# A change to a kernel

A Trainium2 kernel in raw Bass. Each change is traced through the code before it is run; then its result is given, and at the end why.

## The inputs

From the reference program:

~~~python
D_MODEL = 1024
BATCH = 1
SEQ = 256
DEPTH = 2
N_HEADS = 8
HEAD_DIM = 128
N_KV_HEADS = 2
ROPE_FRACTION_DIV = 4
ROPE_THETA = 500000.0
IDX_HEADS = 8
IDX_DIM = 64
TOPK_MAX = 256
Q_BLOCK = 128
CONF_WIDTH = D_MODEL
CONF_KERNEL = 31
SC_WIDTH = D_MODEL
SC_KERNEL = 3
FFN_DIM = 2816
FFN_KERNEL = 3
N_BRANCH = 3
NORM_EPS = 1e-6
Q_COLS = N_HEADS * HEAD_DIM
KV_COLS = N_KV_HEADS * HEAD_DIM
IQ_COLS = IDX_HEADS * IDX_DIM
IK_COLS = IDX_DIM
IW_COLS = IDX_HEADS
A_COLS = 2 * CONF_WIDTH
C_COLS = 3 * SC_WIDTH
G_COLS = N_BRANCH * D_MODEL
_IN_SIZES = (Q_COLS, KV_COLS, KV_COLS, IQ_COLS, IK_COLS, IW_COLS, A_COLS, C_COLS, G_COLS)
N_IN = sum(_IN_SIZES)
IN_SPLITS = tuple(sum(_IN_SIZES[:i + 1]) for i in range(len(_IN_SIZES) - 1))
CTX_LEN = 256
GRID_W = 64
HEAD_DIM_2 = D_MODEL // 16
N_FOURIER_GROUPS = 4
N_NA_HEADS = 4
N_GLA_HEADS = 4
N_GQA_HEADS = 4
N_GQA_KV_HEADS = 2
GQA_GROUP = N_GQA_HEADS // N_GQA_KV_HEADS
GLA_DK = HEAD_DIM_2 // 2
GLA_DV = HEAD_DIM_2
def setup_inputs(seed=0):
    out = dict(first_inputs(seed))
    for name, value in second_inputs(seed + 1).items():
        if name != "x":
            out[name + "_2"] = value
    return out
def setup_inputs(seed=0):
    import zlib
    import numpy as np
    out = dict(_drawn_inputs(seed))
    spreads = {}
    factors = {'q_norm_g': 6.402,
     'k_norm_g': 6.369,
     'conf_conv_b': 4.947,
     'conf_ln_b': 8.0,
     'ffn_conv_b': 4.998,
     'ctx_2': 2.877,
     'b_mod_2': 3.529,
     'na_q_norm_2': 8.0,
     'na_k_norm_2': 8.0,
     'na_rpb_2': 64.0,
     'gla_w_gate_f_2': 4.95,
     'gla_b_gate_f_2': 8.0,
     'gla_w_gate_b_2': 5.601,
     'gla_b_gate_b_2': 8.0,
     'gla_norm_2': 6.219,
     'gqa_q_norm_2': 8.0,
     'gqa_k_norm_2': 8.0}
    for name, (base, spread) in spreads.items():
        noise = np.random.default_rng([zlib.crc32(name.encode()), seed]).standard_normal(out[name].shape)
        drawn = base * np.exp(spread * noise) if base else spread * noise
        out[name] = jnp.asarray(drawn.astype(out[name].dtype))
    for name, factor in factors.items():
        out[name] = (out[name] * factor).astype(out[name].dtype)
    return out
~~~

## The kernel

This version passes the check below. Parts that the changes do not touch are left out, as marked.

~~~python
from contextlib import ExitStack
import numpy as np
import concourse.bass as bass
from concourse import mybir
from concourse.alu_op_type import AluOpType as ALU
ACT = mybir.ActivationFunctionType
F32 = mybir.dt.float32
I32 = mybir.dt.int32
AX_X = mybir.AxisListType.X
P = 128
D = 1024
KT = D // P
S = 256
TT = S // P
DEPTH = 2
HEADS, KV_HEADS, HD = 8, 2, 128
IDX_HEADS, IDX_DIM, TOP_K = 8, 64, 64
CONV_K, SC_K, FFN_K = 31, 3, 3
FFN = 2816
FT = FFN // P
# ... lines 21 to 26 left out
TAKEN = -3.0e38
BANKS = 8
PACK = 12
BANK = 512
SLOTS = 4
GROUPS = ((0, 12), (12, 22))
PROD = 7
WIDE_FIRST = (0, 1, 4, 2, 5, 3, 6)
INDEX_ORDER = (4, 0, 1, 2, 3)
# ... lines 36 to 44 stand in the diff
ARENA = 25064
SLOT = 3072
_w = [HEADS * HD, KV_HEADS * HD, KV_HEADS * HD, IDX_HEADS * IDX_DIM, IDX_DIM, IDX_HEADS, 2 * D, 3 * D, 3 * D]
Q0, K0, V0, IQ0, IK0, IW0, A0, C0, G0 = np.cumsum([0] + _w)[:-1].tolist()
_w2 = [256, 256, 256, 256, 128, 128, 256, 256, 16, 16, 256, 128, 128]
F20, NQ0, NK0, NV0, GQ0, GK0, GV0, GR0, GF0, GB0, AQ0, AK0, AV0 = np.cumsum([0] + _w2)[:-1].tolist()
P1 = {}
_at = 0
for _n, _c in (("norm1", KT), ("norm2", KT), ("qg", 1), ("kg", 1), ("conf_w", KT * CONV_K), ("conf_b", KT),
               ("ln_g", KT), ("ln_b", KT), ("sc_w", KT * SC_K), ("ffn_w", 2 * FT * FFN_K), ("ffn_b", 2 * FT)):
# ... lines 55 to 73 left out
def shape_constants():
# ... lines 75 to 122 left out
    two = lambda m: np.kron(np.eye(2), m)
    c["dft_d"] = np.concatenate([two(np.cos(a)), two(np.sin(a))], axis=1) / np.sqrt(S * HD2)
# ... lines 125 to 131 left out
PIECE_PACKS = ((0, 12), (24, 30))
PIECE_LIST = [c for lo, hi in PIECE_PACKS for c in range(lo, hi)]
ROW_TURNS = (range(24, 48), range(24, 48), range(60, 72))
ROW_LATE = 2
TURNS_AT = {(0, 1): (0,), (1, 0): (1, 2)}
def pack_of(c):
    return [lo <= c < hi for lo, hi in PIECE_PACKS].index(True)
class Plan:
    def __init__(self):
# ... lines 141 to 147 left out
        self.halves = {}
# ... lines 149 to 151 left out
        self.held = set()
# ... lines 153 to 159 left out
    def job(self, *name, chunk=None, on=None):
        self.number[name] = len(self.number)
        if on is not None:
            self.place.append(self.place[self.number[on]])
        else:
            b = self.next_bank % self.ring
            while b in self.held:
                b = (b + 1) % self.ring
            self.place.append((b, self.uses[b]))
            self.uses[b] += 1
            self.next_bank = b + 1
        if chunk is not None:
            if chunk not in self.last_job:
                self.chunks.append(chunk)
            self.last_job[chunk] = self.number[name]
    def hold(self, *name):
        self.held.add(self.place[self.number[name]][0])
    def release(self, *name):
        self.held.discard(self.place[self.number[name]][0])
    def load_early(self, chunk):
        self.chunks.append(chunk)
        self.last_job[chunk] = None
    def half_part(self, name, order):
# ... lines 183 to 190 stand in the diff
def column_turn(p, n, to=EARLY_STEPS):
    for _ in range(n):
        if p.columns < to:
            p.step("modv", 0, p.columns // 2, p.columns % 2)
            p.columns += 1
            if p.columns == EARLY_STEPS:
                p.step("mod_b", 0, 0, 1)
            elif p.columns == COLUMN_STEPS:
                p.step("mod_b", 0, 1, 3)
# ... lines 200 to 207 left out
def mod_turn(p):
    if p.packed < len(PIECE_PACKS) and p.pieces > PIECE_LIST.index(PIECE_PACKS[p.packed][1] - 1):
# ... lines 210 to 227 left out
def plan_first(p, l):
# ... lines 229 to 240 left out
    for i in range(nqk + 2):
        if i < nqk:
            p.step("qk", l, i)
            p.job("qk", l, i, chunk=("qk", l, i // 2))
# ... lines 245 to 247 left out
        if i >= nqk:
            p.step("v", l, i - nqk)
            p.job("v", l, i - nqk, chunk=("v", l))
        if 2 <= i and i % 2:
            p.step("qrot", l, i // 2 - 1)
    for n in range(6):
        if n < 5:
            i = INDEX_ORDER[n]
            p.step("iq", l, n, i)
            p.job("iq", l, n, chunk=("iq", l, i // 2))
# ... lines 258 to 261 left out
    for i in range(KT):
        p.step("a", l, i)
        p.job("agate", l, i, chunk=("a", l, i))
        p.job("aval", l, i, chunk=("a", l, i))
# ... lines 266 to 385 left out
def plan_second(p, l):
# ... lines 387 to 412 left out
        for g, (lo, hi) in enumerate(GROUPS):
# ... lines 414 to 447 left out
    order = [6, 4, 5, 0, 1, 2, 3]
# ... lines 449 to 496 left out
    def gla_scores(s, one, two, three=None):
# ... lines 498 to 638 left out
def build(nc, a, out):
    plan = Plan()
    for l in range(DEPTH):
        plan_first(plan, l)
    plan.late = True
    for l in range(DEPTH):
        plan_second(plan, l)
    job = plan.number
    steps = plan.steps
    with ExitStack() as ctx:
        def sb(name, cols):
            return ctx.enter_context(nc.sbuf_tensor(name, [P, cols], F32))
        def sem(name):
            return ctx.enter_context(nc.semaphore(name))
        psum = ctx.enter_context(nc.psum_tensor("psum", [P, BANKS, BANK], F32))
# ... lines 654 to 698 left out
        wide = arena[:, 0:FT * 2 * S]
        act1 = wide[:, 0:FT * S].rearrange("p (k t) -> p k t", k=FT)
# ... lines 701 to 739 left out
        half_copy1 = c(2, 2, HALF), c(2, 2, HALF)
# ... lines 741 to 756 left out
        assert c.at <= FT * 2 * S
        c = Carve(after_norm)
        wide_copy = c(2, 2, S), c(2, 2, S)
# ... lines 760 to 764 left out
        acth = c(FT, S)
        ah_t1, ah_t3, ah_t4 = c(FT // 2, HALF), c(FT // 2, HALF), c(FT // 2, HALF)
        assert c.at <= FT * 2 * S
        hh_t1, hh_t3, hh_t4 = h_t1[:, :, 0:HALF], h_t3[:, :, 0:HALF], h_t4[:, :, 0:HALF]
        half_copy = wide_copy[0][:, :, :, 0:HALF], wide_copy[1][:, :, :, 0:HALF]
        half_lead, half_low = wide_lead[:, :, 0:S], wide_low[:, 0:HALF]
# ... lines 771 to 781 left out
        assert c.at <= FT * 2 * S
# ... lines 783 to 814 left out
        product_done = sem("product_done")
        bank_free = [sem(f"bank{b}_free") for b in range(BANKS)]
        loaded = [sem(f"slot{s}_loaded") for s in range(SLOTS)]
        x_in, x_in2, ones_in = sem("x_in"), sem("x_in2"), sem("ones_in")
        par_in, inputs_in, gate_w_in = sem("par_in"), sem("inputs_in"), sem("gate_w_in")
        norm_inverse = sem("norm_inverse")
        context_in = sem("context_in")
        bias_in = sem("bias_in")
        small_ready = sem("small_ready")
        c_in, c_ready = sem("c_in"), sem("c_ready")
        late_cleared, late_ready = sem("late_cleared"), sem("late_ready")
        rows_in = [sem("rows0_in"), sem("rows1_in")]
        c_rows_in, c_rows_ready, row_summed, late_consts_in = (sem("c_rows_in"), sem("c_rows_ready"), sem("row_summed"),
                                                               sem("late_consts_in"))
        scalar_step, vector_step = sem("scalar_step"), sem("vector_step")
        x_squared, h_ready = sem("x_squared"), sem("h_ready")
        qk_normed, qk_roped, idx_roped, idx_summed = sem("qk_normed"), sem("qk_roped"), sem("idx_roped"), sem("idx_summed")
        conv_done, centered, c_squared, ln_scaled, conf_ready = (sem("conv_done"), sem("centered"), sem("c_squared"),
# ... lines 833 to 839 stand in the diff
        mod_taken, mod_moved = sem("mod_taken"), sem("mod_moved")
        x2_squared, x2_scaled, h2_ready = sem("x2_squared"), sem("x2_scaled"), sem("h2_ready")
        z_ready = sem("z_ready")
        n_normed, n_roped = sem("n_normed"), sem("n_roped")
        gate_abs, gate_log, decay_log = sem("gate_abs"), sem("gate_log"), sem("decay_log")
        exponents, decays, decayed = sem("exponents"), sem("decays"), sem("decayed")
        gla_ready = sem("gla_ready")
        bias_ready = sem("bias_ready")
        wsum_ready, hsum_ready = sem("wsum_ready"), sem("hsum_ready")
        max2_ready, p2_normed = sem("max2_ready"), sem("p2_normed")
        half_copied, half_silu = sem("half_copied"), sem("half_silu")
        half_asum, half_added = sem("half_asum"), sem("half_added")
        out_done = sem("out_done")
        def bank_of(j):
            return plan.place[j][0]
        def bank(j):
            return psum[:, bank_of(j), :]
        def freed(j):
            return plan.place[j][1] + 1
        def produced(eng, j):
            eng.wait_ge(product_done, j + 1)
# ... lines 861 to 866 left out
        def pieces(name):
            kind, l = name[:2]
            cols = []
            if kind in ("qk", "v", "iq", "a", "c", "g"):
# ... lines 871 to 884 left out
                src = [(w, c0, n) for c0, n in cols]
            elif kind in ("sc_out", "att_out", "conf_out", "wo", "out"):
                w = {"sc_out": "w_sc_out", "att_out": "w_attn_out", "conf_out": "w_conf_out", "wo": "w_o",
                     "out": "w_out_2"}[kind]
                src = [(rows(a[w][l]), 256 * name[2], 256)]
            elif kind == "up":
                w = rows(a["w_up"][l])
                src = [(w, P * name[2], P), (w, FFN + P * name[2], P)]
            elif kind == "uph" and name[2] == FIRST:
                w = rows(a["w_up"][l])
                src = [(w, P * name[3], P), (w, FFN + P * name[3], P)]
            elif kind == "mod":
                src = [(rows(a["w_mod_late"]), 256 * name[2], 256)]
            elif kind == "uph":
                n = name[2] + 1
                src = [(rows(a[f"ffn{n}_w1_2"][l]), P * name[3], P), (rows(a[f"ffn{n}_w3_2"][l]), P * name[3], P)]
            elif kind == "downh":
                lo, hi = GROUPS[name[3]]
                w = a["w_down"] if name[2] == FIRST else a[f"ffn{name[2] + 1}_w2_2"]
                src = [(rows(w[l])[:, lo:hi, :], 2 * P * name[4], 2 * P)]
                return hi - lo, 2 * P, src
            elif kind == "w2":
# ... lines 907 to 910 left out
                src = [(w, c0, n) for c0, n in cols]
            return KT, sum(n for _, _, n in src), src
        slot_of, ready_at = {}, {}
        total = [0] * SLOTS
        for n, name in enumerate(plan.chunks):
# ... lines 916 to 918 left out
        def weights(name):
            kt, width, _ = pieces(name)
            return slots[:, slot_of[name], 0:kt * width].rearrange("p (k c) -> p k c", k=kt)
        part_names = list(plan.parts)
# ... lines 923 to 933 left out
        def weight_sums(name):
            n = KT // 2 if name[0] == "uph" else pieces(name)[0] // 2
            e = plan.parts[name] % 2
            if name[0] == "uph" and name[2] == FIRST:
                buf = up_wsum[:, first_names.index(name) % 3, :]
            else:
                buf = wsum1[:, 1 - e, 0:4 * n * P] if name[2] == FIRST else wsum[:, e, 0:4 * n * P]
            return buf.rearrange("p (s m c) -> p s m c", s=4, m=n)
        def wide(name):
            return name[1:3] in ((0, 0), (0, 1), (1, 0))
        def width(name):
            return S if wide(name) else HALF
        def half_order(name):
# ... lines 947 to 952 stand in the diff
            eng.wait_ge(half_copied, 4 * plan.halves[name] + half_copies(name).index(q) + 1)
        def copy_of(name, q):
# ... lines 955 to 960 stand in the diff
        def val_of(name):
            return half_val1[:, plan.halves[name] % 2, :]
        def low_of(name):
            if name[0] == "uph" and name[2] == FIRST:
                return val_of(name)[:, HALF:S]
            return wide_low if wide(name) else half_low1 if name[2] == FIRST else half_low
        def group_tile(name, i):
            return i - GROUPS[i >= GROUPS[0][1]][0] if wide(name) else i
        down_names = [name for name in plan.halves if name[0] == "downh"]
        up_names = [name for name in plan.halves if name[0] == "uph" and name[2] != FIRST]
        first_names = [name for name in plan.halves if name[0] == "uph" and name[2] == FIRST]
        def top_added(name):
            return down_names.index(name) + 1
        def x_tile_added(eng, l, w, i):
            name = ("downh", l, w, len(GROUPS) - 1, i // 2)
            if i % 2:
                evacuated(eng, job[(*name, PROD - 1)])
# ... lines 978 to 984 stand in the diff
        def sums_at(l, w):
            return l if w == FIRST else DEPTH + ffn_at(l, w)
        mod_t_jobs = [None] + [job[("mod_t", DEPTH - 1, i)] for i in range(len(PIECE_PACKS))]
        part_at = {(st[1], st[2]): late_part if st[3] else mod_part for st in steps if st[0] == "mod_m"}
        def packs(l, i):
            return i + 1
        def mod_count(l, i):
            return plan.last_mod[("mod", l, PIECE_PACKS[i][1] - 1)]
        def unit_before(hd, t, d):
# ... lines 994 to 1001 left out
        def exp_count(l, s, part):
            return exp_steps.index((l, s, part)) + 1
        def mul_count(l, s, part):
            return mul_steps.index((l, s, part)) + 1
        def exp_part(s, part):
            if part == 0:
                lo = 16 if s == 0 else 18
                return expo[:, lo:lo + 2, :]
# ... lines 1010 to 1018 left out
        def toeplitz(eng, l):
            rpb = a["na_rpb_2"]
            for hd in range(4):
                for row in range(4):
                    base = ((l * 4 + hd) * 15 + 7 - row) * 31 + 15 - 63
                    src = bass.AP(tensor=rpb.tensor, offset=base, ap=[[1, 64], [31, 4], [1, 64]])
                    p0 = 64 * ((row + hd) % 2)
                    dst = nab_raw[p0:p0 + 64, hd, row // 2, :].rearrange("p (j c) -> p j c", j=4)
                    eng.dma_start(dst, src).then_inc(bias_in, 16)
# ... lines 1028 to 1041 left out
        def squared_before(l, n):
            order = [(ll, nn) for ll in range(DEPTH) for nn in range(3)]
            return sum(KT + tail_split(*m) for m in order[:order.index((l, n))])
# ... lines 1045 to 1054 left out
        def _(sp):
            sp.wait_ge(x_in, 16)
            sp.wait_ge(x_in2, 16)
            for n, name in enumerate(plan.chunks):
                if n >= SLOTS:
                    before = plan.chunks[n - SLOTS]
                    if before[0] == "mod":
                        sp.wait_ge(mod_taken, plan.last_mod[before])
                    else:
                        sp.wait_ge(product_done, plan.last_job[before] + 1)
# ... lines 1065 to 1073 left out
        def _(pool):
# ... lines 1075 to 1093 left out
            for kind, l, *r in steps:
# ... lines 1095 to 1103 left out
                elif kind == "norm2" and tokens(l, r[0]) > S:
                    n = r[0]
                    for k in range(KT):
                        pool.wait_ge(x2_scaled, spread_count(l, n, k))
                        nc.gpsimd.tensor_scalar(h[:, k, S:2 * S], h[:, k, S:2 * S], mod[:, l, (3 * n + 1) * KT + k, 1:2],
                                                mod[:, l, 3 * n * KT + k, 1:2], ALU.mult, ALU.add).then_inc(z_ready, 1)
# ... lines 1110 to 1129 left out
        def _(act):
            n_step = [0]
            def do(ins, s=None, v=None):
                if s is None:
                    n_step[0] += 1
                    s, v = scalar_step, n_step[0]
                ins.then_inc(s, 1)
                act.wait_ge(s, v)
            def free(ins, j):
                do(ins, bank_free[bank_of(j)], freed(j))
# ... lines 1140 to 1146 left out
            for kind, l, *r in steps:
# ... lines 1148 to 1211 left out
                elif kind in ("cc", "cb"):
                    i, j = r[0], job[(kind, l, r[0])]
                    buf = cct if kind == "cc" else cbt
# ... lines 1215 to 1267 left out
                elif kind == "up_act":
# ... lines 1269 to 1272 left out
                    if i in SEVEN_UP:
                        act.wait_ge(up_tapped, 2 * first_names.index(("uph", l, FIRST, i)) + 1)
                    else:
                        evacuated(act, job[("up", l, i, 0)])
                    do(nc.scalar.activation(up_buf[:, i % 2, 0, :], up_buf[:, i % 2, 0, :], ACT.Silu), up_silu, FT * l + i + 1)
                elif kind == "up_copy":
                    name = ("uph", l, FIRST, r[0])
                    n, j = plan.halves[name], job[("uph", l, FIRST, r[0], 0)]
# ... lines 1281 to 1283 left out
                    do(nc.scalar.activation(copy_of(name, 0), bank(j)[:, 0:HALF], ACT.Copy), half_copied, 4 * n + 1)
                elif kind == "up_taps":
                    i = r[0]
                    n = FT * l + i
                    if n >= 2:
                        act.wait_ge(act_ready, n - 1)
                    for u in range(2):
                        ch = u * FT + i
                        if i in SEVEN_UP:
                            name = ("uph", l, FIRST, i)
                            src = val_of(name) if u else lead_of(name)
                            if u:
                                j, m = job[(*name, PROD - 1)], first_names.index(name)
                                if m >= 2:
                                    act.wait_ge(up_tapped, 2 * m - 2)
                                produced(act, j)
                                free(nc.scalar.activation(src[:, 0:HALF], bank(j)[:, 0:HALF], ACT.Copy), j)
                            else:
                                evacuated(act, job[(*name, 5)])
                        else:
                            j = job[("up", l, i, u)]
                            src = bank(j)[:, 0:S]
                            produced(act, j)
                        do(nc.scalar.activation(up_buf[:, i % 2, u, :], src, ACT.Identity,
                                                scale=par("ffn_w", l, ch * FFN_K + FFN_K - 1), bias=par("ffn_b", l, ch)),
                           up_seeded, 2 * n + u + 1)
                elif kind == "mod_m":
# ... lines 1311 to 1314 left out
                    do(nc.scalar.activation(late_part if r[1] else mod_part, mod_bank, ACT.Copy), mod_moved, n)
                elif kind == "norm2":
# ... lines 1317 to 1321 left out
                    for g in range(KT - 2 if after_down else 0, KT):
                        if n == 2:
                            evacuated(act, job[("out", l, g)])
                        elif after_down:
                            x_tile_added(act, DEPTH - 1, FIRST, g)
                        else:
                            before = (l, 0) if n else (l - 1, 1)
                            if g == KT - 1:
                                act.wait_ge(half_added, top_added(("downh", *before, len(GROUPS) - 1, g // 2)))
# ... lines 1331 to 1343 left out
                                             bias=mod[:, l, 3 * n * KT + k, 0:1]).then_inc(h2_ready, 1)
                    h2_x(act, l, n, KT - 1)
                elif kind in ("uph", "downh"):
                    name = (kind, l, *r)
                    n = plan.halves[name]
                    if n >= 2:
                        evacuated(act, job[(*half_names[n - 2], 5)])
                    for m, q in enumerate(half_copies(name)):
                        if kind == "uph" and r[0] == FIRST and q == 0:
# ... lines 1353 to 1359 stand in the diff
                        evacuated(act, job[(*name, 5)])
                        lead = lead_of(name)
                        do(nc.scalar.activation(lead, lead, ACT.Silu), half_silu, up_names.index(name) + 1)
                    elif r[0] == FIRST and r[1] == len(GROUPS) - 1:
                        if r[2] == 0 and l == DEPTH - 1:
                            act.wait_ge(context_in, 16)
                        if r[2] == KT // 2 - 1:
                            do(nc.scalar.activation(spare_c, eps_c, ACT.Sqrt))
                        for g in range(2 * r[2] - 2, 2 * r[2]) if r[2] else ():
                            x_tile_added(act, l, FIRST, g)
# ... lines 1370 to 1373 left out
                elif kind == "gate_in":
                    j = job[("gate_in", l)]
                    produced(act, j)
                    free(nc.scalar.activation(g32, bank(j), ACT.Copy), j)
# ... lines 1378 to 1386 left out
                elif kind == "np":
# ... lines 1388 to 1394 left out
                    free(nc.scalar.activation(raw2[:, n % 2, 0:T], bank(j)[:, 0:T], ACT.Copy), j)
# ... lines 1396 to 1403 left out
                elif kind == "gp":
# ... lines 1405 to 1407 left out
                    free(nc.scalar.activation(glaqk[:, r[0], 0:T], bank(j)[:, 0:T], ACT.Copy,
                                              scale=32 ** -0.5 if r[0] == 0 else 1.0), j)
                elif kind == "gv":
                    j = job[("gv", l, r[0])]
                    produced(act, j)
                    free(nc.scalar.activation(glav[:, r[0], :], bank(j)[:, 0:256], ACT.Copy), j)
# ... lines 1414 to 1418 left out
                elif kind == "vp":
                    j = job[("vp", l, r[0])]
                    produced(act, j)
                    free(nc.scalar.activation(vtok[:, r[0], :], bank(j)[:, 0:384], ACT.Copy), j)
                elif kind == "fp":
# ... lines 1424 to 1426 left out
                    free(nc.scalar.activation(four[:, r[0], 0:T], bank(j)[:, 0:T], ACT.Copy), j)
# ... lines 1428 to 1432 left out
                elif kind == "g_kt":
                    j = job[("g_kt", l)]
                    produced(act, j)
                    free(nc.scalar.activation(k_tok, bank(j).rearrange("p (d t c) -> p d t c", d=2, t=TT), ACT.Copy), j)
                elif kind == "g_s0":
                    j = job[("g_s0", l, r[0])]
                    produced(act, j)
                    free(nc.scalar.activation(s0[:, r[0], :], bank(j)[:, 0:256], ACT.Copy), j)
# ... lines 1441 to 1517 left out
        def _(dve):
            n_step = [0]
            def do(ins, s=None, v=None):
                if s is None:
                    n_step[0] += 1
                    s, v = vector_step, n_step[0]
                ins.then_inc(s, 1)
                dve.wait_ge(s, v)
            def free(ins, j):
                do(ins, bank_free[bank_of(j)], freed(j))
# ... lines 1528 to 1530 left out
            def act_sums(tiles, sums, n, m, before):
                t1, t3, t4 = sums
                half = tiles.shape[-1] // 2
                b11, b12 = tiles[:, n - 1, 0:half], tiles[:, n - 1, half:]
                b21, b22 = tiles[:, n, 0:half], tiles[:, n, half:]
                do(tt(t1[:, n // 2, :], b12, b11, ALU.subtract))
                do(tt(t3[:, n // 2, :], b22, b12, ALU.subtract))
                do(tt(b12, b22, t1[:, n // 2, :], ALU.subtract))
                do(tt(t4[:, n // 2, :], b21, b12, ALU.subtract), half_asum, before + m + 1)
# ... lines 1540 to 1555 left out
            for kind, l, *r in steps:
# ... lines 1557 to 1627 left out
                elif kind == "conv":
                    i, part = r
                    lo, hi = part * 8, min(part * 8 + 8, CONV_K)
# ... lines 1631 to 1640 left out
                elif kind == "cx":
# ... lines 1642 to 1649 left out
                    for d in (1, 2):
                        do(stt(dst[:, d:S], tmpc[:, 0:S - d], w[d], dst[:, d:S], ALU.mult, ALU.add))
# ... lines 1652 to 1655 left out
                elif kind == "att":
# ... lines 1657 to 1662 left out
                    free(tt(lg[:, n % 2, 0:nk], bank(j)[:, 0:nk], mbias[:, r[1], 0:nk], ALU.add), j)
# ... lines 1664 to 1673 left out
                elif kind == "mean":
                    evacuated(dve, job[("mean", l)])
                    for k in range(KT):
                        do(tt(aconv[:, k, :], aconv[:, k, :], rs[:, 0:S], ALU.subtract), centered, KT * l + k + 1)
# ... lines 1678 to 1688 left out
                elif kind in ("att_out", "conf_out"):
# ... lines 1690 to 1694 left out
                    ins = tt(merged[:, i, :], merged[:, i, :], tmpc, ALU.add)
# ... lines 1696 to 1699 left out
                elif kind == "wo":
# ... lines 1701 to 1704 left out
                    free(tt(x[:, i, 0:S], bank(j)[:, 0:S], x[:, i, 0:S], ALU.add), j)
                elif kind == "up_taps":
                    i = r[0]
                    for u in range(2):
                        ch = u * FT + i
                        if i in SEVEN_UP:
                            name = ("uph", l, FIRST, i)
                            src = val_of(name) if u else lead_of(name)
                        else:
                            j = job[("up", l, i, u)]
                            src = bank(j)
                        dve.wait_ge(up_seeded, 2 * (FT * l + i) + u + 1)
                        for d in (1, 2):
                            o = up_buf[:, i % 2, u, d:S]
                            ins = stt(o, src[:, 0:S - d], par("ffn_w", l, ch * FFN_K + FFN_K - 1 - d), o, ALU.mult, ALU.add)
                            if d == 1:
                                do(ins)
                            elif i in SEVEN_UP:
                                do(ins, up_tapped, 2 * first_names.index(name) + u + 1)
                            else:
                                free(ins, j)
                elif kind == "up_act":
# ... lines 1727 to 1734 stand in the diff
                        dve.wait_ge(c_rows_ready, 1)
                    if s == 0:
                        dve.wait_ge(rows_in[n % 2], 16 * (n // 2 + 1))
                    product = late_product if n >= EARLY_STEPS // 2 else row_product
                    do(stt(product, row_buf[:, n % 2, :], 1.0, c_rows[:, s, :], ALU.mult, ALU.mult,
                           accum_out=mod[:, l, n, s:s + 1]), row_summed, 2 * n + s + 1)
                elif kind == "modw":
                    n, w = r
                    f, s = ROW_TURNS[w][n], w % 2
# ... lines 1744 to 1746 left out
                    buf = row_buf[:, n % 2, :]
                    do(stt(buf, buf, 1.0, late_row, ALU.mult, ALU.mult, accum_out=mod[:, l, f, s:s + 1]),
                       late_row_summed, 2 * PACK * w + n + 1)
                elif kind == "mod_w":
                    lo, n, cols = ROW_TURNS[r[0]][0], len(ROW_TURNS[r[0]]), 2 if r[0] == 1 else 1
                    b0 = l * P2_COLS + P2["b_mod"] + lo
                    m = mod[:, l, lo:lo + n, 0:cols]
                    b = par2[:, b0:b0 + n].rearrange("p (f s) -> p f s", s=1)
                    do(tt(m, m, b.to_broadcast([P, n, cols]), ALU.add))
                    scales_and_gates(l, lo, lo + n, cols)
                elif kind == "mod_b":
                    lo, hi = 3 * KT * r[0], 3 * KT * r[1]
                    b0 = l * P2_COLS + P2["b_mod"]
                    b = par2[:, b0 + lo:b0 + hi].rearrange("p (f s) -> p f s", s=1)
                    do(tt(mod[:, l, lo:hi], mod[:, l, lo:hi], b.to_broadcast([P, hi - lo, 2]), ALU.add))
                    scales_and_gates(l, lo, hi, 2)
                elif kind == "mod_t":
                    i, j = r[0], job[("mod_t", l, r[0])]
                    c0, hi = PIECE_PACKS[i]
                    n = hi - c0
# ... lines 1767 to 1769 left out
                    src = bank(j)[:, 0:4 * PACK].rearrange("p (f r s) -> p f r s", f=2, s=2)[:, :, 0:n, :]
                    b = par2[:, b0:b0 + 2 * n].rearrange("p (r f s) -> p f r s", f=2, s=1)
                    for f in range(2):
                        ins = tt(dst[:, f], src[:, f], b[:, f].to_broadcast([P, n, 2]), ALU.add)
# ... lines 1774 to 1777 left out
                    scales_and_gates(l, 2 * c0, 2 * hi, 2)
                elif kind == "spread2":
# ... lines 1780 to 1787 left out
                    for k in range(KT):
                        tt(h[:, k, 0:T], bank(j)[:, 0:T], x[:, k, 0:T], ALU.mult).then_inc(x2_scaled, 1)
                        if k == half and T == S:
                            h2_x(dve, l, n, half - 1)
                            do(tt(hh_t1, h[:, 0:half, HALF:S], h[:, 0:half, 0:HALF], ALU.subtract), hsum_ready,
                               4 * sums_at(l, n // 2) + 1)
                    dve.wait_ge(x2_scaled, spread_count(l, n, KT - 1))
                    free(nc.vector.memset(spare_v, 0.0), j)
                elif kind == "hsumh":
                    half = KT // 2
                    b11, b12, b21, b22 = h[:, 0:half, 0:HALF], h[:, 0:half, HALF:S], h[:, half:KT, 0:HALF], h[:, half:KT, HALF:S]
                    n = 4 * sums_at(l, r[0])
                    h2_x(dve, l, 2 * r[0], KT - 1)
                    do(tt(b12, b22, hh_t1, ALU.subtract), hsum_ready, n + 2)
                    do(tt(hh_t3, b12, b11, ALU.subtract), hsum_ready, n + 3)
                    do(tt(hh_t4, b21, b12, ALU.subtract), hsum_ready, n + 4)
# ... lines 1804 to 1810 stand in the diff
                        top, low = x[:, 2 * jj, 0:2 * W], x[:, 2 * jj + 1, 0:2 * W]
                        f = (8 if w else 2) * KT + 2 * jj
                        def residual(dst, src, d, s):
# ... lines 1814 to 1830 stand in the diff
                        i = r[1]
                        tiles, at = (act7 if wide(name) else acth), group_tile(name, i)
                        dve.wait_ge(half_silu, up_names.index(name) + 1)
                        do(tt(tiles[:, at, W:], low_sum, lead[:, W:], ALU.mult))
                        produced(dve, j4)
                        free(tt(tiles[:, at, 0:W], bank(j4)[:, 0:W], lead[:, 0:W], ALU.mult), j4)
                        if i % 2:
                            sums = (a_t1, a_t3, a_t4) if wide(name) else (ah_t1, ah_t3, ah_t4)
# ... lines 1839 to 1844 stand in the diff
                            do(residual(low[:, W:], low_sum, 1, 0))
                        produced(dve, j4)
                        free(residual(low[:, 0:W], bank(j4)[:, 0:W], 1, 0), j4)
                elif kind == "wsum":
                    name = (r[1], l, r[0], *r[2:])
                    e = plan.parts[name]
                    a11, a12, a21, a22 = quarters(name)
                    s = weight_sums(name)
                    dve.wait_ge(loaded[slot_of[name]], ready_at[name])
                    if name[0] == "uph" and name[2] == FIRST:
                        m = first_names.index(name)
                        if m >= 3:
                            produced(dve, job[(*first_names[m - 3], PROD - 1)])
                    elif name[:1] + name[2:] == ("downh", FIRST, 0, 0):
# ... lines 1859 to 1861 left out
                    do(tt(s[:, 0], a21, a22, ALU.add))
                    do(tt(s[:, 1], s[:, 0], a11, ALU.subtract))
# ... lines 1864 to 1866 left out
                    do(tt(s[:, 2:4].rearrange("p e m c -> p m e c"), both, twice, ALU.subtract), wsum_ready, e + 1)
                elif kind == "hsum1":
                    n = 4 * sums_at(l, FIRST)
                    half = KT // 2
                    b11, b12, b21, b22 = h[:, 0:half, 0:HALF], h[:, 0:half, HALF:S], h[:, half:KT, 0:HALF], h[:, half:KT, HALF:S]
                    do(tt(hf_t1, b12, b11, ALU.subtract), hsum_ready, n + 1)
                    do(tt(hf_t2, b22, hf_t1, ALU.subtract), hsum_ready, n + 2)
                    do(tt(hf_t3, hf_t2, b11, ALU.subtract), hsum_ready, n + 3)
                    do(tt(hf_t4, b21, hf_t2, ALU.subtract), hsum_ready, n + 4)
                elif kind == "hsum":
                    n = 4 * sums_at(l, r[0])
# ... lines 1878 to 1881 left out
                    do(tt(h_t1, b12, b11, ALU.subtract), hsum_ready, n + 1)
                    h2_x(dve, l, 2 * r[0], KT - 1)
                    h2_z(dve, l, 2 * r[0], KT - 1)
                    do(tt(b12, b22, h_t1, ALU.subtract), hsum_ready, n + 2)
                    do(tt(h_t3, b12, b11, ALU.subtract), hsum_ready, n + 3)
                    do(tt(h_t4, b21, b12, ALU.subtract), hsum_ready, n + 4)
                elif kind == "out":
# ... lines 1889 to 1892 left out
                    for s in range(T // S):
                        xs = x[:, i, s * S:(s + 1) * S]
                        ins = stt(xs, bank(j)[:, s * S:(s + 1) * S], mod[:, l, 5 * KT + i, s:s + 1], xs, ALU.mult, ALU.add)
# ... lines 1896 to 1899 left out
                elif kind == "gate":
# ... lines 1901 to 1903 left out
                    free(ts(la[:, d, :], bank(j), pr2("gate_b" if d else "gate_f", l), 0.0, ALU.add, ALU.min), j)
                    dve.wait_ge(gate_log, n + 1)
                    do(tt(la[:, d, :], la[:, d, :], gabs, ALU.subtract), decay_log, n + 1)
# ... lines 1907 to 1915 left out
                elif kind == "nrot":
# ... lines 1917 to 1921 left out
                    do(tt(nq[:, i, 0:S], nq[:, i, 0:S], tmp2[:, 0:S], ALU.add), n_roped, 3 * l + n + 1)
# ... lines 1923 to 1968 left out
                elif kind == "g_lv":
# ... lines 1970 to 1975 left out
                    for hd in range(4):
                        j = job[("g_lv", l, s, hd, lp)]
                        src = bank(j).rearrange("p (v t c) -> p v t c", v=2, t=TT)
# ... lines 1979 to 2026 left out
        def _(pe):
            mm = nc.tensor.matmul
            def begin(j):
                if freed(j) > 1:
                    pe.wait_ge(bank_free[bank_of(j)], freed(j) - 1)
                return bank(j)
# ... lines 2033 to 2066 left out
            for kind, l, *r in steps:
# ... lines 2068 to 2135 left out
                elif kind in ("sc_out", "att_out", "conf_out", "wo"):
# ... lines 2137 to 2142 left out
                    src = {"sc_out": scv, "att_out": attn, "conf_out": aconv, "wo": merged}[kind]
                    project(job[(kind, l, i)], arrived((kind, l, i // 2)), P * (i % 2), src, S,
# ... lines 2145 to 2150 left out
                elif kind == "mod":
# ... lines 2152 to 2159 left out
                    lo, hi = PIECE_PACKS[pack]
                    if before and i == lo:
                        pe.wait_ge(bank_free[BANKS - 1], before)
                    first, last = i == lo, i == hi - 1
                    if first and packs(l, pack) > 1:
                        pe.wait_ge(mod_moved, packs(l, pack) - 1)
                    c0 = 2 * PACK - 2 - 2 * (i - lo)
                    for k in range(KT):
                        g = k % 4
                        ins = mm(mod_bank[32 * g:32 * g + 32, :], silu_c[:, k, c0:c0 + 32], w[:, k, :],
                                 start=(first and k < 4), stop=(last and k >= 4))
                    ins.then_inc(mod_taken, 1)
                elif kind == "mod_t":
# ... lines 2173 to 2178 left out
                    o = begin(j)
                    for f in range(2):
                        ins = mm(o[:, 2 * PACK * f:2 * PACK * (f + 1)], part[:, f * P:(f + 1) * P], const("sel"),
                                 start=True, stop=True)
                    done(ins)
                elif kind == "norm2":
                    n = r[0]
                    T = tokens(l, n)
                    o = begin(job[("ss2", l, n)])
                    before = squared_before(l, n)
                    for k in range(KT):
                        pe.wait_ge(x2_squared, before + k + 1)
                        split = tail_split(l, n) and k == KT - 1
                        for g in (2, 3, 0, 1) if split else range(T // P):
                            if split and g == 0:
                                pe.wait_ge(x2_squared, before + KT + 1)
                            ins = mm(o[32 * g:32 * g + 32, 0:P], ones[:, 0:32], sq2[:, k, g * P:(g + 1) * P],
# ... lines 2196 to 2199 left out
                elif kind in ("uph", "downh"):
                    w, i = r[0], r[-1]
                    name = (kind, l, *r)
                    W = width(name)
# ... lines 2204 to 2206 left out
                    if kind == "uph":
                        n = KT // 2
                        t1, t3, t4 = (hf_t1, hf_t3, hf_t4) if w == FIRST else (h_t1, h_t3, h_t4) if wide(name) else (hh_t1, hh_t3, hh_t4)
                        even, odd = h[:, 0:n, :], h[:, n:KT, :]
                    else:
                        first_pair, hi = GROUPS[r[1]][0] // 2, GROUPS[r[1]][1] // 2
                        n = hi - first_pair
                        lo = 0 if wide(name) else first_pair
                        tiles = act7 if wide(name) else acth
                        sums = (a_t1, a_t3, a_t4) if wide(name) else (ah_t1, ah_t3, ah_t4)
                        t1, t3, t4 = (t[:, lo:lo + n] for t in sums)
                        even, odd = tiles[:, 2 * lo:2 * (lo + n):2, :], tiles[:, 2 * lo + 1:2 * (lo + n):2, :]
                    t2 = hf_t2 if kind == "uph" and w == FIRST else even[:, :, W:2 * W]
                    src = even[:, :, 0:W], odd[:, :, 0:W], t2, t3, t1, odd[:, :, W:2 * W], t4
                    lhs = a11, a12, s[:, 1], s[:, 3], s[:, 0], s[:, 2], a22
                    order = half_order(name)
                    waits = {4: 1, 2: 2, 3: 3, 6: 4}
# ... lines 2224 to 2230 stand in the diff
                        if kind == "downh" and q < 2:
                            if w == FIRST:
                                pe.wait_ge(act_ready, FT * l + 2 * hi)
# ... lines 2234 to 2249 stand in the diff
                    o = begin(j)
                    for k in range(KT):
                        h2_x(pe, l, 1, k)
                        h2_z(pe, l, 1, k)
                        g = 32 * (k % 4)
                        ins = mm(o[g:g + 32, :], w[:, k, P:P + 32], h[:, k, :], start=(k < 4), stop=(k >= 4))
                    done(ins)
                elif kind == "gate":
                    d = r[0]
                    evacuated(pe, job[("gate_in", l)])
                    pe.wait_ge(gate_w_in, 64)
                    done(mm(begin(job[("gate", l, d)]), gw[:, l, d, :], g32, start=True, stop=True))
# ... lines 2262 to 2267 left out
                elif kind == "nss":
# ... lines 2269 to 2271 left out
                    done(mm(begin(job[("nss", l, n)])[:, 0:T], ones64, sqb2[:, n % 2, 0:T], start=True, stop=True))
                elif kind == "nrot":
                    n, i = r
                    pe.wait_ge(n_normed, 7 * l + n + 1)
                    done(mm(begin(job[("nrot", l, n)])[:, 0:S], const("rot_g"), nq[:, i, 0:S], start=True, stop=True))
# ... lines 2277 to 2286 left out
                elif kind == "g_kt":
                    pe.wait_ge(decayed, mul_count(l, 1, 0))
                    o = begin(job[("g_kt", l)])
# ... lines 2290 to 2294 left out
                elif kind == "g_s0":
# ... lines 2296 to 2298 left out
                    o = begin(job[("g_s0", l, d)])
                    for t in range(TT):
                        ins = mm(o[:, 0:256], k_tok[:, d, t, :], glav[:, TT + t, :], start=(t == 0), stop=(t == TT - 1))
                    done(ins)
                elif kind == "g_x":
                    s = r[0]
                    pe.wait_ge(decayed, mul_count(l, s, 1))
                    o = [begin(job[("g_x", l, s, hd)]) for hd in range(4)]
                    for d in range(2):
                        for hd in range(4):
                            ph = slice(32 * hd, 32 * hd + 32)
                            ins = mm(o[hd][:, d * P:(d + 1) * P], expo[ph, 8, d * P:(d + 1) * P],
# ... lines 2311 to 2313 left out
                elif kind == "g_lv":
# ... lines 2315 to 2317 left out
                    o = [begin(job[("g_lv", l, s, hd, lp)]) for hd in range(4)]
                    for v in range(2):
                        lv = 2 * lp + v + 1
                        diag = lv == GLA_LEVELS
                        for t in range(TT):
                            c0 = (v * TT + t) * P
                            for twice in range(2 if diag else 1):
                                for hd in range(4):
# ... lines 2326 to 2331 left out
                                    ins = mm(o[hd][:, c0:c0 + P], *kq, start=(twice == 0), stop=(twice == 1 or not diag))
                                    if v == 1 and t == TT - 1 and twice == 1 or (v == 1 and t == TT - 1 and not diag):
                                        done(ins)
                elif kind == "g_o":
# ... lines 2336 to 2342 left out
                    halves = [(2 * pr + e, o[64 * e:64 * e + 64, 0:S]) for e in range(2)]
# ... lines 2344 to 2437 left out
                elif kind in ("out", "out_front"):
# ... lines 2439 to 2443 left out
                    if kind == "out_front":
                        o, order = begin(job[("out_front", l, i)]), front
                    elif i < FRONTS:
                        o, order = bank(job[("out", l, i)]), rest
                    else:
                        o, order = begin(job[("out", l, i)]), front + rest
                    for k in order:
# ... lines 2451 to 2456 left out
                        src = mixf if k < 2 else mixt
# ... lines 2458 to 2461 left out
def columns(v, width=P):
# ... lines 2463 to 2498 left out
~~~

## The check

Each version is built for the chip and then run in the instruction-level simulator with its race detector on. The run must end, and the outputs must be finite and agree with the reference within bounds. A version can fail by a data race, a semaphore race, a deadlock, NaN or inf, wrong values, a read of memory that it has not written, or a refusal by the build. The simulator fills memory that was never written with NaN and refuses most reads of bytes that still belong to an earlier tile.

## Change 1, to the kernel above

~~~diff
--- before.py
+++ after.py
@@ -36,9 +36,11 @@
 EARLY = 6
 HALF = S // 2
 FIRST = 2
+UP_SUMS = (5, 11, 17, 21)
 HALF_ORDER = (0, 1, 2, 4, 3, 5, 6)
 HALF_FIRST = (0, 4, 1, 2, 5, 3, 6)
-HALF_BANK = {2: 0, 3: 0, 6: 0, 5: 4}
+HALF_BANK = {2: 0, 3: 0, 6: 0}
+HALF_PAIR = (1, 4, 5)
 HALF_AFTER = {2: 0, 3: 2, 6: 3, 5: 4}
 HALF_COPY = {0: 0, 2: 1, 4: 2, 3: 3}
 SEVEN_UP = [i for i in range(2, FT - 1) if i % 5 != 1]
@@ -183,8 +185,10 @@
         self.parts[name] = len(self.parts)
         self.halves[name] = len(self.halves)
         self.step(*name)
+        held = [q for q in order if q in HALF_PAIR][0]
         for q in order:
-            self.job(*name, q, chunk=name, on=(*name, HALF_BANK[q]) if q in HALF_BANK else None)
+            on = HALF_BANK[q] if q in HALF_BANK else held if q in HALF_PAIR and q != held else None
+            self.job(*name, q, chunk=name, on=None if on is None else (*name, on))
 COLUMN_STEPS = 2 * NMOD * KT
 EARLY_STEPS = 2 * 3 * KT
 FRONTS = 3
@@ -833,7 +837,7 @@
                                                                  sem("ln_scaled"), sem("conf_ready"))
         max_ready, exp_done, p_normed = sem("max_ready"), sem("exp_done"), sem("p_normed")
         sc_ready, merged_ready = sem("sc_ready"), sem("merged_ready")
-        up_tapped = sem("up_tapped")
+        up_tapped, first_asum = sem("up_tapped"), sem("first_asum")
         up_seeded, up_silu, act_ready = sem("up_seeded"), sem("up_silu"), sem("act_ready")
         late_row_in, late_row_ready = sem("late_row_in"), sem("late_row_ready")
         late_rows_in, late_row_summed = [sem("late_rows0_in"), sem("late_rows1_in")], sem("late_row_summed")
@@ -947,6 +951,9 @@
             if name[0] == "uph" and name[-1] == 0:
                 return WIDE_FIRST if wide(name) else HALF_FIRST
             return HALF_ORDER
+        def half_bank(name, q):
+            w = width(name)
+            return bank(job[(*name, q)])[:, w:2 * w] if q in (4, 5) else bank(job[(*name, q)])[:, 0:w]
         def half_copies(name):
             return [q for q in half_order(name) if q in HALF_COPY]
         def copied(eng, name, q):
@@ -955,6 +962,9 @@
             n = HALF_COPY[q]
             buf = wide_copy if wide(name) else half_copy1 if name[2] == FIRST else half_copy
             return buf[n // 2][:, plan.halves[name] % 2, n % 2, :]
+        def lead_copies(name):
+            buf = wide_copy if wide(name) else half_copy1 if name[2] == FIRST else half_copy
+            return buf[0][:, plan.halves[name] % 2, :, :]
         def lead_of(name):
             buf = wide_lead if wide(name) else half_lead1 if name[2] == FIRST else half_lead
             return buf[:, plan.halves[name] % 2, :]
@@ -978,7 +988,7 @@
             else:
                 eng.wait_ge(half_added, top_added(name))
         def sums_of(l, w):
-            return FT // 2 * sums_at(l, w)
+            return FT // 2 * ffn_at(l, w)
         half_names = list(plan.halves)
         def ffn_at(l, w):
             return 2 * l + w
@@ -1353,7 +1363,7 @@
                             continue
                         j = job[(*name, q)]
                         produced(act, j)
-                        do(nc.scalar.activation(copy_of(name, q), bank(j)[:, 0:width(name)], ACT.Copy), half_copied, 4 * n + m + 1)
+                        do(nc.scalar.activation(copy_of(name, q), half_bank(name, q), ACT.Copy), half_copied, 4 * n + m + 1)
                     if kind == "uph" and r[0] == FIRST:
                         pass
                     elif kind == "uph":
@@ -1727,8 +1737,15 @@
                     i = r[0]
                     dve.wait_ge(up_silu, FT * l + i + 1)
                     do(tt(act1[:, i, :], up_buf[:, i % 2, 0, :], up_buf[:, i % 2, 1, :], ALU.mult), act_ready, FT * l + i + 1)
-                    if i % 2:
-                        act_sums(act1, (ah_t1, ah_t3, ah_t4), i, i // 2, sums_of(l, FIRST))
+                    if i in UP_SUMS:
+                        m = UP_SUMS.index(i)
+                        lo = (UP_SUMS[m - 1] + 1 if m else 0) // 2
+                        t1, t3, t4 = (t[:, lo:i // 2 + 1, :] for t in (ah_t1, ah_t3, ah_t4))
+                        top, low = act1[:, 2 * lo:i + 1:2, :], act1[:, 2 * lo + 1:i + 1:2, :]
+                        do(tt(t1, top[:, :, HALF:], top[:, :, 0:HALF], ALU.subtract))
+                        do(tt(t3, low[:, :, HALF:], top[:, :, HALF:], ALU.subtract))
+                        do(tt(top[:, :, HALF:], low[:, :, HALF:], t1, ALU.subtract))
+                        do(tt(t4, low[:, :, 0:HALF], top[:, :, HALF:], ALU.subtract), first_asum, len(UP_SUMS) * l + m + 1)
                 elif kind == "modv":
                     n, s = r
                     if (n, s) == (0, 0):
@@ -1804,7 +1821,7 @@
                 elif kind in ("uph", "downh"):
                     name = (kind, l, *r)
                     W = width(name)
-                    j2, j3, j4 = job[(*name, 1)], job[(*name, 5)], job[(*name, 6)]
+                    j3, j4 = job[(*name, 5)], job[(*name, 6)]
                     lead, low_sum = lead_of(name), low_of(name)
                     if kind == "downh":
                         w, g, jj = r
@@ -1814,17 +1831,13 @@
                             if w == FIRST:
                                 return tt(dst, src, dst, ALU.add)
                             return stt(dst, src, mod[:, l, f + d, s:s + 1], dst, ALU.mult, ALU.add)
-                    copied(dve, name, 0)
-                    produced(dve, j2)
-                    free(tt(lead[:, 0:W], bank(j2)[:, 0:W], copy_of(name, 0), ALU.add), j2)
-                    if kind == "downh" and wide(name):
-                        do(residual(top[:, 0:W], lead[:, 0:W], 0, 0))
                     copied(dve, name, 3)
                     do(tt(low_sum, copy_of(name, 3), copy_of(name, 4), ALU.add))
                     if kind == "downh" and wide(name):
                         do(residual(low[:, W:], low_sum, 1, 1))
                     produced(dve, j3)
-                    free(tt(lead[:, W:], bank(j3)[:, 0:W], copy_of(name, 2), ALU.add), j3)
+                    two = lambda v: v.rearrange("p (a c) -> p a c", a=2)
+                    free(tt(two(lead), two(bank(j3)[:, 0:2 * W]), lead_copies(name), ALU.add), j3)
                     if kind == "uph" and r[0] == FIRST:
                         pass
                     elif kind == "uph":
@@ -1839,6 +1852,7 @@
                             act_sums(tiles, sums, at, i // 2, sums_of(l, r[0]))
                     else:
                         if wide(name):
+                            do(residual(top[:, 0:W], lead[:, 0:W], 0, 0))
                             do(residual(top[:, W:], lead[:, W:], 0, 1), half_added, top_added(name))
                         else:
                             do(residual(top, lead, 0, 0), half_added, top_added(name))
@@ -2224,7 +2238,9 @@
                     for q in order:
                         if q in (2, 4) and order.index(q) == min(order.index(2), order.index(4)):
                             pe.wait_ge(wsum_ready, plan.parts[name] + 1)
-                            if kind == "downh":
+                            if kind == "downh" and w == FIRST:
+                                pe.wait_ge(first_asum, len(UP_SUMS) * l + UP_SUMS.index(2 * hi - 1) + 1)
+                            elif kind == "downh":
                                 pe.wait_ge(half_asum, sums_of(l, w) + hi)
                         if kind == "uph" and i == (SEVEN_UP[0] if w == FIRST else 0) and q in waits:
                             pe.wait_ge(hsum_ready, 4 * sums_at(l, w) + waits[q])
@@ -2234,16 +2250,17 @@
                             else:
                                 evacuated(pe, job[("uph", l, w, 2 * hi - 2 + q, PROD - 1)])
                         j = job[(*name, q)]
+                        o = half_bank(name, q)
+                        second = q in (1, 4) and order.index(q) == max(order.index(1), order.index(4))
                         if q in HALF_AFTER:
                             copied(pe, name, HALF_AFTER[q])
-                            o = bank(j)
-                        else:
-                            o = begin(j)
+                        elif not second:
+                            begin(j)
                         for k in range(n):
                             if kind == "uph" and i == 0 and q < 2:
                                 h2_x(pe, l, 2 * w, n * q + k)
-                            ins = mm(o[:, 0:W], lhs[q][:, k, :], src[q][:, k, :], start=(q not in HALF_AFTER and k == 0),
-                                     stop=(k == n - 1), skip_group_check=q in HALF_AFTER)
+                            ins = mm(o, lhs[q][:, k, :], src[q][:, k, :], start=(q not in HALF_AFTER and not second and k == 0),
+                                     stop=(k == n - 1), skip_group_check=q in HALF_AFTER or second)
                         done(ins)
                 elif kind == "gate_in":
                     j, w = job[("gate_in", l)], arrived(("w2", l, "gk"))
~~~

### Trace

1. The hunks in order.
 - Constants: `UP_SUMS` is new, 5 leaves `HALF_BANK`, and `HALF_PAIR = (1, 4, 5)` is new.
 - `half_part`: products 1, 4 and 5 of a part share one bank.
 - Semaphore `first_asum` is new.
 - `half_bank` puts q 4 and 5 at columns `w:2*w` and the others at `0:w`.
 - `lead_copies` gives both lead copies as one view.
 - `sums_of` counts from `ffn_at`.
 - ACT copies read `half_bank`.
 - DVE `up_act` sums in four batches.
 - DVE `uph`/`downh` loses its read of `j2`; one add now writes all of `lead`, and the wide residual of the top half moves later.
 - PE waits on `first_asum` for FIRST, and q 1 and q 4 share a bank through `second`.

2. Job placement. `HALF_ORDER` (0,1,2,4,3,5,6) gives held = 1, with 4 and 5 on 1. `WIDE_FIRST` (0,1,4,2,5,3,6) also gives 1. `HALF_FIRST` (0,4,1,2,5,3,6) gives held = 4, with 1 and 5 on 4. `on` always names a job already numbered. The bank is one use, so it must be freed once. DVE frees it at `j3` (job 5), and the `j2` free is gone. `j4` frees the bank of job 0. The counts agree.

3. Size. Wide: W = 256, so q 4 occupies 256:512 of a 512-column bank. Half: 128:256. Both fit in one bank.

4. Does the second group in the bank start cleanly? In `HALF_ORDER`, q=1, k=0 has start true, which clears the bits of the whole bank on the written quadrants and sets only columns 0:W. q=4 is `second` with start false: its columns are clear, so k=0 overwrites and later k add. q=5 adds onto q=4 after `copied(pe, name, 4)`. In `HALF_FIRST` the parts of 4 and 1 swap, with the same result: q=1 does not clear q=4's bits, so q=5 still adds. The Trainium skill's PSUM page gives exactly this idiom, first_mm only on the first matmul in the bank, with disjoint columns. The values hold.

5. The combined add. `lead_copies` is `buf[0][:, parity, :, :]`, holding q=0 (`HALF_COPY` 0) and q=2 (`HALF_COPY` 1). The bank's columns 0:W hold q=1 and W:2W hold q 4 plus 5. So lead low = q1 + copy0 and lead high = q5 + copy2, as the removed lines had it. All views are [P,2,W]. One input is in PSUM and one in SBUF, which VectorE may take. Was `copied(dve, name, 0)` needed? `copied(dve, name, 3)` waits for `4*n + 4`, since 3 comes last in every `half_copies` order: 0,2,4,3 or 0,4,2,3. It covers all four. `produced(dve, j3)` covers q=1, because 1 precedes 5 in each order and product_done is a running count.

6. The moved residual. `residual(top[:, 0:W], lead[:, 0:W], 0, 0)` now runs after the lead add and before the one that raises `half_added`. `do` waits on each, so `half_added` still implies both halves of the top tile.

7. Batched sums. m=0, i=5: lo 0, t[0:3], top tiles 0,2,4, low 1,3,5. m=1, i=11: lo 3, t[3:6], tiles 6..11. m=2, i=17: lo 6, t[6:9], tiles 12..17. m=3, i=21: lo 9, t[9:11], top 18,20, low 19,21. The shapes match and all 11 pairs are covered. The formulas equal `act_sums`: b12−b11, b22−b12, b22−t1, b21−new b12. Each `do` waits, so the reads of t1 and the new b12 are ordered.

8. `first_asum`. PE for group 0 has hi = 6: `UP_SUMS.index(11)` = 1, wait 4l+2. For group 1, hi = 11: index(21) = 3, wait 4l+4. DVE sets 4l+m+1, so these are reached. q 0 and 1 read only columns 0:HALF under `act_ready`, which the sums do not write. For half_asum, second-module bases are now 11·(2l+w): 0, 11, 22, 33. FIRST no longer increments it in the printed lines, so the base matches. Any use of half_asum in left-out lines is unseen.

9. Could the longer hold on the pair bank deadlock? Each part now takes two banks instead of three. DVE frees the pair bank after q=5 and the copies of its own part, none of which wait on a later part. The PE `begin` for a later part waits on an earlier part's free. No cycle appears in the printed lines.

10. Who touches the pair bank while PE writes it? `HALF_ORDER`: q=1, then q=2 (bank of job 0), then q=4. Nothing reads the pair bank before q=4 is done. ACT copies q=4 while PE runs q=3 in the other bank, and q=5 waits for copy 4. That is ordered. `WIDE_FIRST`: q=1, q=4, then q=2 elsewhere, then q=5 after copy 4. Also ordered.

11. `HALF_FIRST`: is it reached? `half_order` gives it to an `uph` with last index 0 that is not wide. FIRST parts come from `SEVEN_UP`, whose least index is 2, so they do not qualify. `wide` covers (0,0), (0,1) and (1,0), leaving ("uph", 1, 1, 0). The `hsumh` step, `hh_t1` and `half_copy` serve that case. The plan lines that add it are left out, but those steps point to its presence.

12. Trace of ("uph", 1, 1, 0). PE: q=0; q=4, `begin`, start true, columns 128:256, then `done`; q=1, where `second = q in (1, 4) and order.index(q) == max(...)` is true (index 2 over 1). So neither `copied` nor `begin` runs for q=1. Four matmuls go into columns 0:128 of the same bank, each after `h2_x(pe, l, 2 * w, n * q + k)`, for tiles 4..7.
 ACT: `half_copies` is 0,4,2,3. After copy 0 it does `produced(act, j)` with j = job 4, then reads `half_bank(name, 4)`, columns 128:256. It does not wait for job 1. PE does not wait for copy 4 until q=5.

13. Does something else order q=1 against copy 4? ACT passes `h2_x(act, l, n, KT - 1)` before its uph step, so tile 7 is ready. That is the same event that releases q=1's last matmul, not its completion. Copy 0 then stands between on ACT, which delays the read but is no wait on PE. PE may still be writing columns 0:128 while ACT reads 128:256, all partitions, same bank. Before the change q=4 and q=1 had separate banks. The skill's PSUM page says a TensorE write and a ScalarE read in the same bank and quadrant collide even at disjoint columns, and that the guard must be by bank.

14. Weighing. Sums, counts, flags and frees close. One unordered pair stands: q=1's matmuls against ACT's copy of q=4 in part ("uph", 1, 1, 0). The doubt is whether the detector judges by bank or by bytes, since the columns are disjoint, and whether it needs actual overlap in time. The forecast is a PSUM bank conflict reported as a data race.

Verdict before the run: it fails with a data race (chance of passing: 36 in 100).

### Result

The version failed with a data race.

~~~text
PsumBankConflict: PSUM bank conflict (core 0): Activation READ(psum) and the earlier PE WRITE(psum) both use PSUM bank 6, partitions 0-31, and nothing orders them: the earlier instruction is PE instruction #8076 and engine Activation is only synchronized with PE instructions through #8072.
Prior Instruction I-26364 :  PE Matmult wait:S[h2_ready]>=48 out=[dt.float32@psum_set+3072:[[4096, 128], [1, 128]]] in=[dt.float32@hh_set+3584:[[4096, 128], [1, 128]], dt.float32@ring_set+1792:[[12288, 128], [1, 128]]] start_tensor_calc=False stop_tensor_calc=True tile_size=(128, 128) tile_position=(0, 0)  update:S[product_done]++1
Current Instruction I-6088 : ACT Activation wait:S[product_done]>=1660 out=[dt.float32@arena_set+12800:[[25064, 128], [1, 128]]] in=[dt.float32@psum_set+3200:[[4096, 128], [1, 128]], 0, 1, 0] func=ActivationFunctionType.Copy  update:S[half_copied]++1
~~~

## Trying a fix

Steps 12 and 13 found this: PE #8076, writing `psum_set+3072`, ends product 1 of ("uph", 1, 1, 0) in bank 6; the Activation reading `psum_set+3200` copies product 4. Its `product_done` wait of 1660 reaches only #8072. The copy must also wait for product 1.

~~~diff
--- before.py
+++ after.py
@@ -1363,5 +1363,5 @@
                             continue
                         j = job[(*name, q)]
-                        produced(act, j)
+                        produced(act, max(j, job[(*name, 1)]) if q == 4 else j)
                         do(nc.scalar.activation(copy_of(name, q), half_bank(name, q), ACT.Copy), half_copied, 4 * n + m + 1)
                     if kind == "uph" and r[0] == FIRST:
~~~

In `HALF_FIRST` the copy's wait rises to 1661, past the last matmul of product 1; in the other two orders product 1 comes earlier and the wait is unchanged. No cycle appears: product 1 needs normalised tiles for which ACT has already waited, and PE waits for copy 4 only at product 5. No count or space changes. The remaining risk is a later fault in the last half-width parts or wrong values at the end. Chance of passing: 88 in 100.

The patched version passed the check.

The run confirms that the wait for product 1 closes the conflict and that no later fault fails the check; the patched version was not run on a chip. It cures the fault, and gives up ACT's copy of product 4 running beside product 1 in `HALF_FIRST` parts. The part's name follows from the message: the matmul waits on `h2_ready` and writes 128 columns, and among the half-width parts the printed lines give that wait only to ("uph", 1, 1, 0). That the wait is unchanged in the other two orders rests on left-out plan lines, which number each part's products.

## Why change 1 failed

The deciding rule is from the Trainium skill's PSUM page, and the checker applies it: a TensorE write and a ScalarE read must be ordered by bank and quadrant, disjoint columns included. Colliding reads mostly return wrong data, so on a chip the copy of product 4 could come out wrong if the two overlap. Before the change product 1 had its own bank, so waiting for product 4 alone was enough.

The trace in hindsight. The forecast was right, and by the real cause. Steps 12 and 13 decided it, and they hold.

Step 11 rested on left-out plan lines for the use of `HALF_FIRST`; the message confirms it, since the wait for product 4 ends at #8072, four matmuls before the end of product 1. Step 14 doubted whether the detector "judges by bank or by bytes" and whether it needs overlap in time: it reported columns 128 apart, on the ground that "nothing orders them".

Step 8 left unseen uses of `half_asum` open; the patched version passed with the new counts, so no such use failed this check.

To carry over. When PSUM products are merged into one bank at disjoint columns, check for every issue order that each other engine's access to one product is ordered, one way or the other, against every matmul that writes the same bank and quadrant.
